# A change to a kernel

A Trainium2 kernel in Tile. Each change is traced through the code before it is run; then its result is given, and at the end why.

## The inputs

From the reference program:

~~~python
D_MODEL = 1024
BATCH = 1
SEQ = 512
DEPTH = 2
DA_HEADS = 4
DA_QK_DIM = 64
DA_V_DIM = 2 * DA_QK_DIM
RET_HEADS = 4
RET_QK_DIM = 64
RET_V_DIM = 64
RET_CHUNK = 128
SC_WIDTH = 256
SC_GROUPS = 4
CONV_W = 3
D_FF = 2816
REL_BUCKETS = 32
REL_MAX_DIST = 128
ROPE_THETA = 10000.0
Q_BLOCK = 128
EPS = 1e-6
N_BRANCH = 3
DA_QK_W = DA_HEADS * 2 * DA_QK_DIM
DA_V_W = DA_HEADS * DA_V_DIM
RET_QK_W = RET_HEADS * RET_QK_DIM
RET_V_W = RET_HEADS * RET_V_DIM
IN_SPLITS = (DA_QK_W, DA_QK_W, DA_V_W,
             RET_QK_W, RET_QK_W, RET_V_W, RET_V_W,
             SC_WIDTH, SC_WIDTH, SC_WIDTH,
             N_BRANCH * D_MODEL)
IN_WIDTH = 2 * DA_QK_W + DA_V_W + 2 * RET_QK_W + 2 * RET_V_W + 3 * SC_WIDTH + N_BRANCH * D_MODEL
kernel_name = "hybrid_gated_diffattn_retention_shortconv"
_drawn_inputs = setup_inputs
def setup_inputs(seed: int = 0) -> dict:
    key = jax.random.key(seed)
    ks = jax.random.split(key, 24)
    f32 = jnp.float32
    nrm = lambda k, shape, s: jax.random.normal(k, shape, f32) * s
    gain = lambda k, shape: 1.0 + 0.05 * jax.random.normal(k, shape, f32)
    return {
        "x": nrm(ks[0], (BATCH, SEQ, D_MODEL), 1.0),
        "rel_bias": nrm(ks[1], (REL_BUCKETS, DA_HEADS), 0.5),
        "norm_mix_g": gain(ks[2], (DEPTH, D_MODEL)),
        "w_in": nrm(ks[3], (DEPTH, D_MODEL, IN_WIDTH), D_MODEL ** -0.5),
        "b_gate": nrm(ks[4], (DEPTH, N_BRANCH * D_MODEL), 0.02),
        "da_q_norm_g": gain(ks[5], (DEPTH, DA_QK_DIM)),
        "da_k_norm_g": gain(ks[6], (DEPTH, DA_QK_DIM)),
        "da_lambda": nrm(ks[7], (DEPTH, 4, DA_QK_DIM), 0.1),
        "da_subln_g": gain(ks[8], (DEPTH, DA_V_DIM)),
        "ret_norm_g": gain(ks[9], (DEPTH, RET_V_DIM)),
        "sc_conv_w": nrm(ks[10], (DEPTH, CONV_W, SC_WIDTH), CONV_W ** -0.5),
        "sc_conv_b": nrm(ks[11], (DEPTH, SC_WIDTH), 0.02),
        "w_branch_da": nrm(ks[12], (DEPTH, DA_V_W, D_MODEL), DA_V_W ** -0.5),
        "w_branch_ret": nrm(ks[13], (DEPTH, RET_V_W, D_MODEL), RET_V_W ** -0.5),
        "w_branch_sc": nrm(ks[14], (DEPTH, SC_WIDTH, D_MODEL), SC_WIDTH ** -0.5),
        "w_out": nrm(ks[15], (DEPTH, D_MODEL, D_MODEL), 0.5 * D_MODEL ** -0.5),
        "norm_ffn_g": gain(ks[16], (DEPTH, D_MODEL)),
        "w_ffn_in": nrm(ks[17], (DEPTH, D_MODEL, 2 * D_FF), D_MODEL ** -0.5),
        "ffn_conv_w": nrm(ks[18], (DEPTH, CONV_W, D_FF), CONV_W ** -0.5),
        "ffn_conv_b": nrm(ks[19], (DEPTH, D_FF), 0.02),
        "w_ffn_out": nrm(ks[20], (DEPTH, D_FF, D_MODEL), 0.5 * D_FF ** -0.5),
    }
def setup_inputs(seed=0):
    import zlib
    import numpy as np
    out = dict(_drawn_inputs(seed))
    spreads = {}
    factors = {'b_gate': 8.0,
     'da_q_norm_g': 3.538,
     'da_k_norm_g': 3.935,
     'da_subln_g': 3.94,
     'ret_norm_g': 4.405,
     'sc_conv_b': 7.136,
     'ffn_conv_b': 7.273}
    for name, (base, spread) in spreads.items():
        noise = np.random.default_rng([zlib.crc32(name.encode()), seed]).standard_normal(out[name].shape)
        drawn = base * np.exp(spread * noise) if base else spread * noise
        out[name] = __import__('jax').numpy.asarray(drawn.astype(out[name].dtype))
    for name, factor in factors.items():
        out[name] = (out[name] * factor).astype(out[name].dtype)
    return out
~~~

## The kernel

This version passes the check below. Lines that stand in the diff are not repeated here, as marked.

~~~python
import math
from contextlib import ExitStack
import numpy as np
import concourse.bass as bass
import concourse.tile as tile
from concourse import mybir
from concourse.masks import make_identity
# ... lines 8 to 13 stand in the diff
PSUM = bass.MemoryType.PSUM
DRAM = bass.MemoryType.DRAM
P = 128
D = 1024
S = 512
DEPTH = 2
KT = D // P
ST = S // P
H = 4
DFF = 2816
FT = DFF // P
GROUPS = (8, 7, 7)
BUCKETS = 32
# ... lines 27 to 38 stand in the diff
    wp = ctx.enter_context(tc.tile_pool(name="wp", bufs=3))
    tp = ctx.enter_context(tc.tile_pool(name="tp", bufs=1))
    sp = ctx.enter_context(tc.tile_pool(name="sp", bufs=4))
    pm = ctx.enter_context(tc.tile_pool(name="pm", bufs=4, space=PSUM))
    pa = ctx.enter_context(tc.tile_pool(name="pa", bufs=4, space=PSUM))
    dr = ctx.enter_context(tc.tile_pool(name="dr", bufs=1, space=DRAM))
# ... lines 45 to 60 stand in the diff
        return pa.tile([P, S], F32, tag="aux", name=name)
    def weights(src, name):
        n = src.shape[1]
        with tc.high_priority():
            raw = wp.tile([P, n], F32, tag="raw", name="raw_" + name, padded_shape=[P, D])
            nc.sync.dma_start(raw, src)
            hi = wp.tile([P, n], F32R, tag="hi", name="hi_" + name, padded_shape=[P, D])
            lo = wp.tile([P, n], F32R, tag="lo", name="lo_" + name, padded_shape=[P, D])
            A.copy(hi, raw)
            V.tensor_tensor(lo, raw, hi.bitcast(F32), ALU.subtract)
        return hi, lo
    def mm3(o, a, b, start, stop):
        T.matmul(o, a[0], b[0], start=start, stop=False)
        T.matmul(o, a[0], b[1], start=False, stop=False)
        T.matmul(o, a[1], b[0], start=False, stop=stop)
    def split(src, hi, lo, g=None):
        if g is None:
            A.copy(hi, src)
            V.tensor_tensor(lo, src, hi.bitcast(F32), ALU.subtract)
        else:
            A.activation(hi, src, AF.Copy, scale=g)
            V.scalar_tensor_tensor(lo, src, g, hi.bitcast(F32), ALU.mult, ALU.subtract)
        return hi, lo
    def split2(src, t, g=None):
        n = src.shape[-1]
        return split(src, t[:, 0, :n], t[:, 1, :n], g)
    ident = cp.tile([P, P], F32, name="ident")
# ... lines 88 to 95 stand in the diff
    pars = []
    for l in range(DEPTH):
        p_ = cp.tile([P, NPAR], F32, name=f"par{l}")
        nc.scalar.dma_start(p_, par[l])
# ... lines 100 to 106 stand in the diff
    rb = cp.tile([BUCKETS + 1, H], F32, name="rb")
    V.memset(rb[BUCKETS : BUCKETS + 1], -BIG)
    nc.scalar.dma_start(rb[:BUCKETS], relb)
    cuts = ((0, 512), (512, 640))
    oh = []
    for a, b in cuts:
        t = temp(f"oh{a}", b - a)[: BUCKETS + 1]
        nc.scalar.dma_start(t, onehot[:, a:b])
        oh.append(t)
    bias_t = cp.tile([P, H, S], F32, name="bias_t")
    for h in range(H):
        rbb = temp(f"rbb{h}", P)[: BUCKETS + 1]
        V.tensor_copy(rbb, rb[:, h : h + 1].broadcast_to([BUCKETS + 1, P]))
        skew = dr.tile([P * 640], F32, name=f"skew{h}")
        for (a, b), o in zip(cuts, oh):
            ps = aux(f"psb{h}_{a}")
            T.matmul(ps[:, : b - a], rbb, o, start=True, stop=True)
            line = temp(f"line{h}_{a}", b - a)
            V.tensor_copy(line, ps[:, : b - a])
            nc.scalar.dma_start(skew.rearrange("(p n) -> p n", n=640)[:, a:b], line)
        src = skew[127 : 127 + 639 * P].rearrange("(p n) -> p n", n=639)
        nc.scalar.dma_start(bias_t[:, h], src[:, :S])
# ... lines 129 to 134 stand in the diff
        ss = temp(f"ss{name}")
        for k in range(KT):
            g = pt[:, which + k : which + k + 1]
            hi = cp.tile([P, S], F32R, tag=f"xh{k}", name=f"xh{k}_{name}")
            lo = cp.tile([P, S], F32R, tag=f"xl{k}", name=f"xl{k}_{name}")
            xg.append(split(x[k], hi, lo, g))
            if k == 0:
                A.activation(ss, x[k], AF.Square)
            else:
                sq = temp(f"sq{k}{name}")
                A.activation(sq, x[k], AF.Square)
                V.tensor_tensor(ss, ss, sq, ALU.add)
        ps = aux(f"pss{name}")
        for st in range(ST):
            T.matmul(ps[:, st : st + 1], ss[:, st * P : (st + 1) * P], ones[:, 0:1], start=True, stop=True)
# ... lines 150 to 162 stand in the diff
        for k, xk in enumerate(xg):
            sl = slice(k * P, (k + 1) * P)
            mm3(ps, (w[0][:, sl], w[1][:, sl]), xk, k == 0, k == len(xg) - 1)
    def rms_cols(sq, n, scale, name):
        ms = small(n, f"ms{name}")
        V.tensor_reduce(ms, sq, AX.X, ALU.add)
# ... lines 169 to 175 stand in the diff
        for st in range(ST):
            T.transpose(ps[:, st * P : (st + 1) * P], src(st), ident)
        return ps
    def conv(dst, padt, wcol, bcol):
        A.activation(dst, padt[:, 2 : S + 2], AF.Identity, bias=bcol, scale=wcol(2))
        V.scalar_tensor_tensor(dst, padt[:, 1 : S + 1], wcol(1), dst, ALU.mult, ALU.add)
        V.scalar_tensor_tensor(dst, padt[:, 0:S], wcol(0), dst, ALU.mult, ALU.add)
    def layer(l):
        pt = pars[l]
        L = f"L{l}"
# ... lines 186 to 192 stand in the diff
        A.activation(ls, ls, AF.Exp)
        nlam = sp.tile([P, 1], F32, tag="nlam", name=f"nlam{L}", bufs=2)
        V.tensor_tensor(nlam, ls[:, 1:2], ls[:, 0:1], ALU.subtract)
        V.tensor_scalar(nlam, nlam, -lam_init, None, ALU.add)
        xg, r, rB = norm_x(l, G_MIX, f"m{L}")
        r2 = small(4, f"r2{L}")
        V.tensor_tensor(r2, r, r, ALU.mult)
        V.tensor_scalar(r2, r2, 1.0 / 64, None, ALU.mult)
        rh = small(4, f"rh{L}")
        V.tensor_scalar(rh, r, 0.5, None, ALU.mult)
        rqk = sp.tile([P, ST, 2, 2], F32, tag="rqk", name=f"rqk{L}", bufs=2)
# ... lines 204 to 221 stand in the diff
                            (hi[:, sl], lo[:, sl]),
                            k == 0,
                            k == KT - 1,
# ... lines 225 to 274 stand in the diff
                qs = slice(i * P, (i + 1) * P)
                z = small(2, f"z{nm}")
                e = []
# ... lines 278 to 310 stand in the diff
                po.rearrange("p (g d) -> p g d", d=P),
# ... lines 312 to 447 stand in the diff
            project(y, ps, w)
            V.scalar_tensor_tensor(x[e], ps, 0.5, x[e], ALU.mult, ALU.add)
        xg, r, rB = norm_x(l, G_FFN, f"f{L}")
        f0 = 0
        for grp, width in enumerate(GROUPS):
            act = []
            for fi in range(width):
                f = f0 + fi
                ps = main(f"pg{f}{L}")
                project(xg, ps, weights(wf[l, 2 * f], f"fg{L}{f}"))
                padt = pads[f % 2]
                V.tensor_tensor(padt[:, 2 : S + 2], ps, rB, ALU.mult)
                c = temp(f"c{f}{L}")
                wc = FF_W + 3 * f
                conv(c, padt, lambda t: pt[:, wc + t : wc + t + 1], pt[:, FF_B + f : FF_B + f + 1])
                th = temp(f"fth{f}{L}")
                A.activation(th, c, AF.Tanh, scale=0.5)
                V.scalar_tensor_tensor(c, th, 1.0, c, ALU.add, ALU.mult)
                ps = main(f"pu{f}{L}")
                project(xg, ps, weights(wf[l, 2 * f + 1], f"fu{L}{f}"))
# ... lines 468 to 479 stand in the diff
                ps = main(f"p2{grp}{d}{L}")
                project(act, ps, w)
                V.scalar_tensor_tensor(x[d], ps, 0.5, x[d], ALU.mult, ALU.add)
                if l == DEPTH - 1 and grp == len(GROUPS) - 1:
                    nc.sync.dma_start(out[:, d], x[d])
            f0 += width
    for l in range(DEPTH):
        layer(l)
def _consts():
    f = np.float32
    onehot = np.zeros((BUCKETS + 1, 640), f)
    half = BUCKETS // 2
    for n in range(640):
        dist = 511 - n
        if dist < 0:
            onehot[BUCKETS, n] = -1.0
            continue
        b = dist
        if dist >= half:
            b = half + int(math.log(dist / half) / math.log(MAX_DIST / half) * (BUCKETS - half))
            b = min(b, BUCKETS - 1)
        onehot[b, n] = -1.0
    inv = (f(10000.0) ** (-np.arange(32, dtype=f) / f(32))).astype(f)
    ang = (np.arange(S, dtype=f)[:, None] * inv[None, :]).astype(f).astype(np.float64)
    cs, sn = np.cos(ang), np.sin(ang)
    table = np.stack([np.concatenate([cs, cs], 1), np.concatenate([-sn, sn], 1)], 0).astype(f)
# ... lines 506 to 534 stand in the diff
    a["w2"] = cols(i["w_ffn_out"], KT)
    par = np.zeros((DEPTH, P, NPAR), np.float32)
    par[:, :, G_MIX : G_MIX + 8] = i["norm_mix_g"].reshape(DEPTH, KT, P).transpose(0, 2, 1)
    par[:, :, G_FFN : G_FFN + 8] = i["norm_ffn_g"].reshape(DEPTH, KT, P).transpose(0, 2, 1)
    par[:, :, B_GATE : B_GATE + 24] = i["b_gate"].reshape(DEPTH, 24, P).transpose(0, 2, 1)
    par[:, :, G_Q] = np.concatenate([i["da_q_norm_g"]] * 2, 1)
    par[:, :, G_K] = np.concatenate([i["da_k_norm_g"]] * 2, 1)
    par[:, :, G_SUB] = i["da_subln_g"]
    par[:, :, G_RET] = np.concatenate([i["ret_norm_g"]] * 2, 1)
    par[:, :, SC_W : SC_W + 6] = i["sc_conv_w"].reshape(DEPTH, 3, 2, P).transpose(0, 3, 2, 1).reshape(DEPTH, P, 6)
    par[:, :, SC_B : SC_B + 2] = i["sc_conv_b"].reshape(DEPTH, 2, P).transpose(0, 2, 1)
    par[:, :, FF_W : FF_W + 66] = i["ffn_conv_w"].reshape(DEPTH, 3, FT, P).transpose(0, 3, 2, 1).reshape(DEPTH, P, 66)
    par[:, :, FF_B : FF_B + 22] = i["ffn_conv_b"].reshape(DEPTH, FT, P).transpose(0, 2, 1)
    a["par"] = par
    a["lamp"] = C(i["da_lambda"])
# ... lines 550 to 556 stand in the diff
    arrays = _layout({k: np.asarray(v) for k, v in inputs.items()})
    nc = _bacc.Bacc("TRN2", target_bir_lowering=False, num_devices=1)
    maps, args = {}, []
    for name in _ORDER:
        a = arrays[name]
        maps[f"in_{name}"] = a
        args.append(nc.dram_tensor(f"in_{name}", a.shape, mybir.dt.from_np(a.dtype), kind="ExternalInput").ap())
    args.append(nc.dram_tensor("out_0", (P, KT, S), F32, kind="ExternalOutput").ap())
    with tile.TileContext(nc) as tc:
        trunk(tc, *args)
    r = _run(nc, [maps], core_ids=[0])
    got = r.results[0]["out_0"]
    return np.ascontiguousarray(got.transpose(1, 0, 2).reshape(D, S).T)[None]
~~~

## The check

Each version is built for the chip and then run in the instruction-level simulator with its race detector on. The run must end, and the outputs must be finite and agree with the reference within bounds. A version can fail by a data race, a semaphore race, a deadlock, NaN or inf, wrong values, a read of memory that it has not written, or a refusal by the build. The simulator fills memory that was never written with NaN and refuses most reads of bytes that still belong to an earlier tile. Tile gives a tile its slot at its first write; tiles of one tag take their slots in the order in which the code first writes them, while other ready work may be reordered; a deadlock over slots is found when the kernel is built.

## Change 1, to the kernel above

~~~diff
--- before.py
+++ after.py
@@ -8,6 +8,7 @@
 from concourse._compat import with_exitstack
 F32 = mybir.dt.float32
 F32R = mybir.dt.float32r
+I32 = mybir.dt.int32
 AF = mybir.ActivationFunctionType
 ALU = mybir.AluOpType
 AX = mybir.AxisListType
@@ -27,12 +28,13 @@
 MAX_DIST = 128
 EPS = 1e-6
 BIG = 1.0e30
-NCH = 5
 NTU = 30
+GAP = 4
+RATIO = 1.0
 G_MIX, G_FFN, B_GATE, G_Q, G_K, G_SUB, G_RET = 0, 8, 16, 40, 41, 42, 43
 SC_W, SC_B, FF_W, FF_B, NPAR = 44, 50, 52, 118, 140
 @with_exitstack
-def trunk(ctx, tc, xT, wn, wt, wb, wo, wf, w2, par, lamp, relb, onehot, mask, rope, gtab, out):
+def trunk(ctx, tc, xT, wr, wh, wt, wda, wret, wsc, wo, wf, w2, par, lamp, relb, onehot, mask, rope, gtab, out):
     nc = tc.nc
     V, A, G, T = nc.vector, nc.scalar, nc.gpsimd, nc.tensor
     cp = ctx.enter_context(tc.tile_pool(name="cp", bufs=1))
@@ -45,16 +47,26 @@
     def temp(name, w=S):
         return tp.tile([P, w], F32, tag="s", name=name, bufs=7, padded_shape=[P, S])
     def gslot(name):
-        return tp.tile([P, S], F32, tag="g", name=name, bufs=6)
-    def pair(tag, bufs):
-        def make(name, w=S):
-            return tp.tile([P, 2, w], F32R, tag=tag, name=name, bufs=bufs, padded_shape=[P, 2, S])
-        return make
-    pairN, pairO, pairA = pair("N", 4), pair("om", 8), pair("aT", 2)
-    def quad(name):
-        return tp.tile([P, 4, S], F32R, tag="Q", name=name, bufs=2)
+        return tp.tile([P, S], F32, tag="g", name=name, bufs=10)
+    def pairN(name):
+        return tp.tile([P, 2, S], F32R, tag="N", name=name, bufs=15)
+    def pairA(name, w=S):
+        return tp.tile([P, 2, w], F32R, tag="aT", name=name, bufs=2, padded_shape=[P, 2, S])
+    def wide(name, dt=F32R):
+        return tp.tile([P, ST, 256], dt, tag="N", name=name, bufs=15)
+    def run(steps):
+        for _ in steps:
+            pass
+    def weave(first, second, n):
+        due = 0.0
+        for _ in first:
+            due += n
+            while due >= 1.0:
+                next(second, None)
+                due -= 1.0
+        run(second)
     def small(n, name):
-        return sp.tile([P, n], F32, tag=f"s{n}", name=name)
+        return sp.tile([P, n], F32, tag=f"s{n}", name=name, bufs=8)
     def main(name):
         return pm.tile([P, S], F32, tag="main", name=name)
     def aux(name):
@@ -88,8 +100,6 @@
     make_identity(nc, ident)
     ones = cp.tile([P, P], F32, name="ones")
     G.memset(ones, 1.0)
-    mhalf = cp.tile([P, 8], F32, name="mhalf")
-    G.memset(mhalf, -0.5)
     x = [cp.tile([P, S], F32, name=f"x{k}") for k in range(KT)]
     for k in range(KT):
         nc.scalar.dma_start(x[k], xT[:, k])
@@ -100,7 +110,7 @@
         pars.append(p_)
     rope_t = cp.tile([P, 2, ST, 64], F32, name="rope_t")
     nc.scalar.dma_start(rope_t, rope)
-    gtab_t = cp.tile([P, 4, ST, 2], F32, name="gtab_t")
+    gtab_t = cp.tile([P, ST, 8], F32, name="gtab_t")
     nc.scalar.dma_start(gtab_t, gtab)
     mask_t = cp.tile([P, P], F32, name="mask_t")
     nc.scalar.dma_start(mask_t, mask)
@@ -129,6 +139,14 @@
     pads = [cp.tile([P, S + 2], F32, name=f"pad{i}") for i in range(2)]
     for t in pads:
         G.memset(t[:, 0:2], 0.0)
+    def rsqrt(f, v, n, name):
+        t = sp.tile([P, n], F32, tag=f"nt{n}", name=f"nt{name}", bufs=2)
+        V.tensor_scalar(t.bitcast(I32), v.bitcast(I32), 1, None, ALU.logical_shift_right)
+        V.tensor_scalar(f.bitcast(I32), t.bitcast(I32), -1.0, float(0x5F3759DF), ALU.mult, ALU.add)
+        for _ in range(3):
+            V.scalar_tensor_tensor(t, f, -0.5, f, ALU.mult, ALU.mult)
+            V.tensor_tensor(t, t, v, ALU.mult)
+            V.scalar_tensor_tensor(f, t, 1.5, f, ALU.add, ALU.mult)
     def norm_x(l, which, name):
         pt = pars[l]
         xg = []
@@ -150,13 +168,13 @@
         ms = small(4, f"ms{name}")
         V.tensor_scalar(ms, ps[:, 0:4], 1.0 / D, EPS, ALU.mult, ALU.add)
         r = sp.tile([P, 4], F32, tag="r", name=f"r{name}", bufs=2)
-        G.tensor_tensor(r, ms, mhalf[:, 0:4], ALU.pow)
+        rsqrt(r, ms, 4, name)
         diag = temp(f"diag{name}")
         for st in range(ST):
             V.tensor_scalar(diag[:, st * P : (st + 1) * P], ident, r[:, st : st + 1], None, ALU.mult)
         pr = aux(f"pr{name}")
         T.matmul(pr, ones, diag, start=True, stop=True)
-        rB = sp.tile([P, S], F32, tag="rB", name=f"rB{name}", bufs=2)
+        rB = sp.tile([P, S], F32, tag="rB", name=f"rB{name}", bufs=1)
         A.copy(rB, pr)
         return xg, r, rB
     def project(xg, ps, w):
@@ -169,7 +187,7 @@
         s = scale if isinstance(scale, float) else scale
         V.tensor_scalar(ms, ms, s, EPS, ALU.mult, ALU.add)
         f = small(n, f"f{name}")
-        G.tensor_tensor(f, ms, mhalf[:, 0:n], ALU.pow)
+        rsqrt(f, ms, n, name)
         return f
     def transposes(src, name):
         ps = aux(name)
@@ -186,7 +204,7 @@
         lam_init = 0.8 - 0.6 * math.exp(-0.3 * l)
         lpt = temp(f"lam{L}", 256).rearrange("p (a d) -> p a d", d=64)
         nc.scalar.dma_start(lpt, lamp[l].partition_broadcast(P))
-        lp = small(128, f"lp{L}").rearrange("p (a d) -> p a d", a=2)
+        lp = temp(f"lp{L}", 128).rearrange("p (a d) -> p a d", a=2)
         V.tensor_tensor(lp, lpt[:, 0::2], lpt[:, 1::2], ALU.mult)
         ls = small(2, f"ls{L}")
         V.tensor_reduce(ls, lp, AX.X, ALU.add)
@@ -204,18 +222,17 @@
         rb_ = r.unsqueeze(2).broadcast_to([P, ST, 2])
         V.tensor_scalar(rqk[:, :, 0], rb_, -0.125, None, ALU.mult)
         V.tensor_scalar(rqk[:, :, 1], rb_, 1.0, None, ALU.mult)
-        rret = sp.tile([P, 4, ST, 2], F32, tag="rret", name=f"rret{L}", bufs=2)
-        for c in range(4):
-            V.tensor_tensor(rret[:, c], gtab_t[:, c], rb_, ALU.mult)
-        def natural(c, evacuate):
-            ps = [main(f"pn{c}{st}{L}") for st in range(ST)]
+        rret = sp.tile([P, ST, 8], F32, tag="rret", name=f"rret{L}", bufs=2)
+        V.tensor_tensor(rret, gtab_t, r.unsqueeze(2).broadcast_to([P, ST, 8]), ALU.mult)
+        def natural(src, w, name, evacuate):
+            ps = [main(f"pn{name}{st}")[:, :w] for st in range(ST)]
             for u in range(4):
-                hi, lo = weights(wn[l, c, u], f"n{L}{c}{u}")
+                hi, lo = weights(src[u], f"n{name}{u}")
                 for st in range(ST):
                     cols = slice(st * P, (st + 1) * P)
                     for j in range(2):
                         k = 2 * u + j
-                        sl = slice(j * S, (j + 1) * S)
+                        sl = slice(j * w, (j + 1) * w)
                         mm3(
                             ps[st],
                             (xg[k][0][:, cols], xg[k][1][:, cols]),
@@ -225,50 +242,64 @@
                         )
                     if u == 3:
                         evacuate(st, ps[st])
-        ret = []
+                yield
+        rr = []
+        g8 = lambda t: t.rearrange("p (g d) -> p g d", d=64)
+        def evacuate_rqk(st, ps):
+            pre = temp(f"pre{st}{L}")
+            V.tensor_tensor(g8(pre), g8(ps), rret[:, st].unsqueeze(2).broadcast_to([P, 8, 64]), ALU.mult)
+            t = gslot(f"rr{st}{L}")
+            tb = temp(f"tb{st}{L}")
+            cs = rope_t[:, 0, st].unsqueeze(1).broadcast_to([P, 8, 64])
+            sn = rope_t[:, 1, st].unsqueeze(1).broadcast_to([P, 8, 64])
+            V.tensor_tensor(g8(t), g8(pre), cs, ALU.mult)
+            V.tensor_tensor(g8(tb)[:, :, 0:32], g8(pre)[:, :, 32:64], sn[:, :, 0:32], ALU.mult)
+            V.tensor_tensor(g8(tb)[:, :, 32:64], g8(pre)[:, :, 0:32], sn[:, :, 32:64], ALU.mult)
+            V.tensor_tensor(t, t, tb, ALU.add)
+            rr.append(t)
+        run(natural(wr[l, 0], S, f"rqk{L}", evacuate_rqk))
+        rv = (wide(f"rvh{L}"), wide(f"rvl{L}"))
+        sg = wide(f"sg{L}", F32)
+        def evacuate_rvg(st, ps):
+            A.activation(sg[:, st], ps[:, 256:512], AF.Tanh, scale=rh[:, st : st + 1])
+            split(ps[:, 0:256], rv[0][:, st], rv[1][:, st], r[:, st : st + 1])
+            V.scalar_tensor_tensor(sg[:, st], sg[:, st], 1.0, ps[:, 256:512], ALU.add, ALU.mult)
+        run(natural(wr[l, 1], S, f"rvg{L}", evacuate_rvg))
+        qkv = [None] * H
         def head_chunk(h):
-            nat = tp.tile([P, ST, 256], F32, tag="N", name=f"nat{h}{L}", bufs=4)
+            nat = wide(f"nat{h}{L}", F32)
             v = pairN(f"v{h}{L}")
-            pre = temp(f"pre{h}{L}")
+            ms = small(16, f"msqk{h}{L}")
             def evacuate(st, ps):
                 nm = f"{h}{st}{L}"
                 sl = slice(st * P, (st + 1) * P)
+                A.copy(nat[:, st], ps[:, 0:256])
                 sq = temp(f"sq{nm}", 256)
                 A.activation(sq, ps[:, 0:256], AF.Square)
-                f = rms_cols(sq.rearrange("p (g d) -> p g d", d=64), 4, r2[:, st : st + 1], f"qk{nm}")
-                V.tensor_tensor(f, f, rqk[:, st].rearrange("p a b -> p (a b)"), ALU.mult)
-                V.tensor_tensor(
-                    nat[:, st].rearrange("p (g d) -> p g d", d=64),
-                    ps[:, 0:256].rearrange("p (g d) -> p g d", d=64),
-                    f.unsqueeze(2).broadcast_to([P, 4, 64]),
-                    ALU.mult,
-                )
                 split(ps[:, 256:384], v[:, 0, sl], v[:, 1, sl], r[:, st : st + 1])
-                V.tensor_tensor(
-                    pre[:, sl].rearrange("p (g d) -> p g d", d=64),
-                    ps[:, 384:512].rearrange("p (g d) -> p g d", d=64),
-                    rret[:, h, st].unsqueeze(2).broadcast_to([P, 2, 64]),
-                    ALU.mult,
-                )
-            natural(h, evacuate)
-            rr = gslot(f"rr{h}{L}")
-            tb = temp(f"tb{h}{L}")
-            v4 = lambda t: t.rearrange("p (s g d) -> p s g d", s=ST, d=64)
-            cs = rope_t[:, 0].unsqueeze(2).broadcast_to([P, ST, 2, 64])
-            sn = rope_t[:, 1].unsqueeze(2).broadcast_to([P, ST, 2, 64])
-            V.tensor_tensor(v4(rr), v4(pre), cs, ALU.mult)
-            V.tensor_tensor(v4(tb)[:, :, :, 0:32], v4(pre)[:, :, :, 32:64], sn[:, :, :, 0:32], ALU.mult)
-            V.tensor_tensor(v4(tb)[:, :, :, 32:64], v4(pre)[:, :, :, 0:32], sn[:, :, :, 32:64], ALU.mult)
-            V.tensor_tensor(rr, rr, tb, ALU.add)
-            ret.append(rr)
-            return nat, v
+                V.tensor_reduce(ms[:, 4 * st : 4 * st + 4], g8(sq), AX.X, ALU.add)
+            qkv[h] = nat, v
+            yield from natural(wh[l, h], 384, f"h{h}{L}", evacuate)
+            m4 = ms.rearrange("p (s g) -> p s g", g=4)
+            V.tensor_tensor(m4, m4, r2.unsqueeze(2).broadcast_to([P, ST, 4]), ALU.mult)
+            V.tensor_scalar(ms, ms, EPS, None, ALU.add)
+            f = small(16, f"fqk{h}{L}")
+            rsqrt(f, ms, 16, f"qk{h}{L}")
+            yield
+            V.tensor_tensor(f, f, rqk.rearrange("p s a b -> p (s a b)"), ALU.mult)
+            n4 = nat.rearrange("p s (g d) -> p (s g) d", d=64)
+            V.tensor_tensor(n4, n4, f.unsqueeze(2).broadcast_to([P, 16, 64]), ALU.mult)
         om = [None] * KT
-        def attention(h, nat, v):
-            qk = quad(f"qk{h}{L}")
+        def attention(h):
+            nat, v = qkv[h]
+            qk = []
             for n, gc in ((0, G_Q), (1, G_K)):
                 ps = transposes(lambda st: nat[:, st, n * P : (n + 1) * P], f"pt{n}{h}{L}")
-                split(ps, qk[:, 2 * n], qk[:, 2 * n + 1], pt[:, gc : gc + 1])
+                qk.append(split2(ps, pairN(f"qk{n}{h}{L}"), pt[:, gc : gc + 1]))
+            q, k = qk
+            yield
             po = aux(f"po{h}{L}")
+            zs = sp.tile([P, 4], F32, tag="zs", name=f"zs{h}{L}", bufs=2)
             for i in range(ST):
                 W = (i + 1) * P
                 nm = f"{h}{i}{L}"
@@ -278,33 +309,37 @@
                 for m in range(2):
                     rows = slice(m * 64, (m + 1) * 64)
                     pS = aux(f"pS{m}{nm}")
-                    mm3(
-                        pS[:, :W],
-                        (qk[rows, 0, qs], qk[rows, 1, qs]),
-                        (qk[rows, 2, :W], qk[rows, 3, :W]),
-                        True,
-                        True,
-                    )
+                    mm3(pS[:, :W], (q[0][rows, qs], q[1][rows, qs]), (k[0][rows, :W], k[1][rows, :W]), True, True)
                     s_ = temp(f"s{m}{nm}", W)
                     mn = small(1, f"mn{m}{nm}")
                     V.tensor_tensor_reduce(s_, pS[:, :W], bias_t[:, h, S - W : S], 1.0, 3.0e38, ALU.add, ALU.min, mn)
                     A.activation(s_, s_, AF.Exp, bias=mn, scale=-1.0, accum_out=z[:, m : m + 1])
                     e.append(s_)
-                V.reciprocal(z, z)
-                V.tensor_tensor(z[:, 1:2], z[:, 1:2], nlam, ALU.mult)
-                V.tensor_scalar(e[1], e[1], z[:, 1:2], None, ALU.mult)
-                V.scalar_tensor_tensor(e[0], e[0], z[:, 0:1], e[1], ALU.mult, ALU.add)
+                yield
+                c = small(2, f"c{nm}")
+                V.reciprocal(c, z)
+                V.tensor_copy(zs[:, i : i + 1], c[:, 0:1])
+                V.scalar_tensor_tensor(c[:, 1:2], c[:, 1:2], nlam, z[:, 0:1], ALU.mult, ALU.mult)
+                V.scalar_tensor_tensor(e[0], e[1], c[:, 1:2], e[0], ALU.mult, ALU.add)
                 pT = aux(f"pT{nm}")
                 for J in range(i + 1):
                     T.transpose(pT[:, J * P : (J + 1) * P], e[0][:, J * P : (J + 1) * P], ident)
                 ah, al = split2(pT[:, :W], pairA(f"aT{nm}"))
+                yield
                 for J in range(i + 1):
                     js = slice(J * P, (J + 1) * P)
                     mm3(po[:, qs], (ah[:, js], al[:, js]), (v[:, 0, js], v[:, 1, js]), J == 0, J == i)
             sq = temp(f"sqo{h}{L}")
             A.activation(sq, po, AF.Square)
-            f = rms_cols(sq.rearrange("p (g d) -> p g d", d=P), 4, 1.0 / P, f"o{h}{L}")
-            V.tensor_scalar(f, f, 1.0 - lam_init, None, ALU.mult)
+            ms = small(4, f"mso{h}{L}")
+            V.tensor_reduce(ms, sq.rearrange("p (g d) -> p g d", d=P), AX.X, ALU.add)
+            V.tensor_tensor(ms, ms, zs, ALU.mult)
+            V.tensor_tensor(ms, ms, zs, ALU.mult)
+            V.tensor_scalar(ms, ms, 1.0 / P, EPS, ALU.mult, ALU.add)
+            f = small(4, f"fo{h}{L}")
+            rsqrt(f, ms, 4, f"o{h}{L}")
+            yield
+            V.scalar_tensor_tensor(f, f, 1.0 - lam_init, zs, ALU.mult, ALU.mult)
             on = temp(f"on{h}{L}")
             V.tensor_tensor(
                 on.rearrange("p (g d) -> p g d", d=P),
@@ -312,136 +347,154 @@
                 f.unsqueeze(2).broadcast_to([P, 4, P]),
                 ALU.mult,
             )
+            yield
             ps = transposes(lambda st: on[:, st * P : (st + 1) * P], f"pto{h}{L}")
-            om[h] = split2(ps, pairO(f"om{h}{L}"), pt[:, G_SUB : G_SUB + 1])
-        c0 = head_chunk(0)
-        c1 = head_chunk(1)
-        attention(0, *c0)
-        c2 = head_chunk(2)
-        attention(1, *c1)
-        c3 = head_chunk(3)
-        attention(2, *c2)
-        rv = quad(f"rv{L}").rearrange("p (a b) s -> p a (b s)", a=2).rearrange("p a (s e) -> p a s e", s=ST)
-        sg = tp.tile([P, ST, 256], F32, tag="N", name=f"sg{L}", bufs=4)
-        def evacuate_ret(st, ps):
-            split(ps[:, 0:256], rv[:, 0, st], rv[:, 1, st], r[:, st : st + 1])
-            A.activation(sg[:, st], ps[:, 256:512], AF.Tanh, scale=rh[:, st : st + 1])
-            V.scalar_tensor_tensor(sg[:, st], sg[:, st], 1.0, ps[:, 256:512], ALU.add, ALU.mult)
-        natural(4, evacuate_ret)
-        attention(3, *c3)
-        for p in range(2):
-            kn = split2(ret[2 + p], pairN(f"kn{p}{L}"))
-            rT = quad(f"rT{p}{L}")
-            for n, c in ((0, p), (1, 2 + p)):
-                ps = transposes(lambda st: ret[c][:, st * P : (st + 1) * P], f"ptr{c}{L}")
-                split(ps, rT[:, 2 * n], rT[:, 2 * n + 1])
-            es = slice(p * P, (p + 1) * P)
-            pR = aux(f"pR{p}{L}")
-            for n in range(1, ST):
-                for m in range(n):
-                    ms_ = slice(m * P, (m + 1) * P)
-                    mm3(
-                        pR[:, (n - 1) * P : n * P],
-                        (kn[0][:, ms_], kn[1][:, ms_]),
-                        (rv[:, 0, m, es], rv[:, 1, m, es]),
-                        m == 0,
-                        m == n - 1,
+            om[h] = split2(ps, pairN(f"om{h}{L}"), pt[:, G_SUB : G_SUB + 1])
+        def retention():
+            kn = (wide(f"knh{L}"), wide(f"knl{L}"))
+            for st in range(ST):
+                split(rr[st][:, 256:512], kn[0][:, st], kn[1][:, st])
+            for p in range(2):
+                rT = []
+                for c in (p, 2 + p):
+                    ps = transposes(lambda st: rr[st][:, c * P : (c + 1) * P], f"ptr{c}{L}")
+                    rT.append(split2(ps, pairN(f"rT{c}{L}")))
+                rq, rk = rT
+                yield
+                es = slice(p * P, (p + 1) * P)
+                pR = aux(f"pR{p}{L}")
+                for n in range(1, ST):
+                    for m in range(n):
+                        ms_ = slice(m * P, (m + 1) * P)
+                        mm3(
+                            pR[:, (n - 1) * P : n * P],
+                            (kn[0][:, m, es], kn[1][:, m, es]),
+                            (rv[0][:, m, es], rv[1][:, m, es]),
+                            m == 0,
+                            m == n - 1,
+                        )
+                R = split2(pR[:, : 3 * P], pairA(f"R{p}{L}", 3 * P))
+                yield
+                po = aux(f"por{p}{L}")
+                for hh in range(2):
+                    h = 2 * p + hh
+                    rows = slice(hh * 64, (hh + 1) * 64)
+                    pS = aux(f"pS{h}{L}")
+                    for n in range(ST):
+                        ns = slice(n * P, (n + 1) * P)
+                        mm3(
+                            pS[:, ns],
+                            (rk[0][rows, ns], rk[1][rows, ns]),
+                            (rq[0][rows, ns], rq[1][rows, ns]),
+                            True,
+                            True,
+                        )
+                    d_ = temp(f"rd{h}{L}")
+                    V.tensor_tensor(
+                        d_.rearrange("p (n i) -> p n i", n=ST),
+                        pS.rearrange("p (n i) -> p n i", n=ST),
+                        mask_t.unsqueeze(1).broadcast_to([P, ST, P]),
+                        ALU.mult,
                     )
-            R = split2(pR[:, : 3 * P], pairA(f"R{p}{L}", 3 * P))
-            po = aux(f"por{p}{L}")
-            for hh in range(2):
-                h = 2 * p + hh
-                rows = slice(hh * 64, (hh + 1) * 64)
-                pS = aux(f"pS{h}{L}")
-                for n in range(ST):
-                    ns = slice(n * P, (n + 1) * P)
-                    mm3(
-                        pS[:, ns],
-                        (rT[rows, 2, ns], rT[rows, 3, ns]),
-                        (rT[rows, 0, ns], rT[rows, 1, ns]),
-                        True,
-                        True,
-                    )
-                d_ = temp(f"rd{h}{L}")
+                    PT = split2(d_, pairA(f"PT{h}{L}"))
+                    hs = slice(h * 64, (h + 1) * 64)
+                    yield
+                    for n in range(ST):
+                        ns = slice(n * P, (n + 1) * P)
+                        o = po[:, n * P + hh * 64 : n * P + (hh + 1) * 64]
+                        mm3(o, (PT[0][:, ns], PT[1][:, ns]), (rv[0][:, n, hs], rv[1][:, n, hs]), True, n == 0)
+                        if n:
+                            cs = slice((n - 1) * P + hh * 64, (n - 1) * P + (hh + 1) * 64)
+                            mm3(o, (rq[0][rows, ns], rq[1][rows, ns]), (R[0][rows, cs], R[1][rows, cs]), False, True)
+                pov = po.rearrange("p (g d) -> p g d", d=64)
+                sq = temp(f"sqr{p}{L}")
+                sqv = sq.rearrange("p (g d) -> p g d", d=64)
+                A.activation(sqv, pov, AF.Square)
+                f = rms_cols(sqv, 8, 1.0 / 64, f"r{p}{L}")
+                yield
+                fv = f.rearrange("p (n a) -> p n a", a=2)
+                V.tensor_tensor(fv, fv, rh.unsqueeze(2).broadcast_to([P, ST, 2]), ALU.mult)
+                on = temp(f"onr{p}{L}")
                 V.tensor_tensor(
-                    d_.rearrange("p (n i) -> p n i", n=ST),
-                    pS.rearrange("p (n i) -> p n i", n=ST),
-                    mask_t.unsqueeze(1).broadcast_to([P, ST, P]),
-                    ALU.mult,
+                    on.rearrange("p (g d) -> p g d", d=64), pov, f.unsqueeze(2).broadcast_to([P, 8, 64]), ALU.mult
                 )
-                PT = split2(d_, pairA(f"PT{h}{L}"))
-                hs = slice(h * 64, (h + 1) * 64)
-                for n in range(ST):
-                    ns = slice(n * P, (n + 1) * P)
-                    o = po[:, n * P + hh * 64 : n * P + (hh + 1) * 64]
-                    mm3(o, (PT[0][:, ns], PT[1][:, ns]), (rv[:, 0, n, hs], rv[:, 1, n, hs]), True, n == 0)
-                    if n:
-                        cs = slice((n - 1) * P + hh * 64, (n - 1) * P + (hh + 1) * 64)
-                        mm3(o, (rT[rows, 0, ns], rT[rows, 1, ns]), (R[0][rows, cs], R[1][rows, cs]), False, True)
-            pov = po.rearrange("p (g d) -> p g d", d=64)
-            sq = temp(f"sqr{p}{L}")
-            sqv = sq.rearrange("p (g d) -> p g d", d=64)
-            A.activation(sqv, pov, AF.Square)
-            f = rms_cols(sqv, 8, 1.0 / 64, f"r{p}{L}")
-            fv = f.rearrange("p (n a) -> p n a", a=2)
-            V.tensor_tensor(fv, fv, rh.unsqueeze(2).broadcast_to([P, ST, 2]), ALU.mult)
-            on = temp(f"onr{p}{L}")
-            V.tensor_tensor(
-                on.rearrange("p (g d) -> p g d", d=64), pov, f.unsqueeze(2).broadcast_to([P, 8, 64]), ALU.mult
-            )
-            onv = on.rearrange("p (n e) -> p n e", n=ST)
-            V.tensor_tensor(onv, onv, sg[:, :, es], ALU.mult)
-            ps = transposes(lambda st: on[:, st * P : (st + 1) * P], f"ptor{p}{L}")
-            om[4 + p] = split2(ps, pairO(f"omr{p}{L}"), pt[:, G_RET : G_RET + 1])
+                onv = on.rearrange("p (n e) -> p n e", n=ST)
+                V.tensor_tensor(onv, onv, sg[:, :, es], ALU.mult)
+                yield
+                ps = transposes(lambda st: on[:, st * P : (st + 1) * P], f"ptor{p}{L}")
+                om[4 + p] = split2(ps, pairN(f"omr{p}{L}"), pt[:, G_RET : G_RET + 1])
         def proj_T(u, name):
             w = weights(wt[l, u], f"t{L}{u}")
             ps = main(f"pt{name}")
             project(xg, ps, w)
             return ps
-        for j in range(2):
+        def shortconv(j):
             ev = []
             for b in (1, 2, 0):
-                e = temp(f"sc{b}{j}{L}")
+                if ev:
+                    yield
+                e = gslot(f"sc{b}{j}{L}")
                 V.tensor_tensor(e, proj_T(2 * b + j, f"sc{b}{j}{L}"), rB, ALU.mult)
                 ev.append(e)
             padt = pads[j]
             V.tensor_tensor(padt[:, 2 : S + 2], ev[0], ev[1], ALU.mult)
-            y = temp(f"scy{j}{L}")
+            y = gslot(f"scy{j}{L}")
             wc = SC_W + 3 * j
             conv(y, padt, lambda t: pt[:, wc + t : wc + t + 1], pt[:, SC_B + j : SC_B + j + 1])
             V.tensor_tensor(y, y, ev[2], ALU.mult)
-            om[6 + j] = split2(y, pairO(f"oms{j}{L}"))
-        bh = small(24, f"bh{L}")
+            om[6 + j] = split2(y, pairN(f"oms{j}{L}"))
+        bh = sp.tile([P, 24], F32, tag="bh", name=f"bh{L}", bufs=1)
         V.tensor_scalar(bh, pt[:, B_GATE : B_GATE + 24], 0.5, None, ALU.mult)
-        def results(names):
-            out_ = [pairN(n) for n in names[:4]]
-            for n in range(4, len(names), 2):
-                q = quad(names[n])
-                out_ += [q[:, 0:2], q[:, 2:4]]
-            return out_
-        ys = None
+        def gate(b, d):
+            j = b * KT + d
+            t = gslot(f"gt{j}{L}")
+            V.tensor_tensor(t, proj_T(6 + j, f"g{j}{L}"), rB, ALU.mult)
+            A.activation(t, t, AF.Tanh, bias=bh[:, j : j + 1], scale=0.5)
+            return t
+        def branch(t, d, b, w, ks, mats):
+            ps = main(f"pb{d}{b}{L}")
+            for n, k in enumerate(ks):
+                sl = slice(k * P, (k + 1) * P)
+                mm3(ps, (w[0][:, sl], w[1][:, sl]), mats[n], n == 0, n == len(ks) - 1)
+            V.scalar_tensor_tensor(t, t, 1.0, ps, ALU.add, ALU.mult)
+        acc = [None] * KT
+        def side(b, src, mats):
+            for d in range(KT):
+                t = gate(b, d)
+                yield
+                if d % 2 == 0:
+                    w = weights(src[l, d // 2], f"b{b}{L}{d}")
+                branch(t, d, b, w, range(2 * (d % 2), 2 * (d % 2) + 2), mats())
+                if acc[d] is None:
+                    acc[d] = t
+                else:
+                    V.tensor_tensor(acc[d], acc[d], t, ALU.add)
+                yield
+        def chain():
+            yield from retention()
+            for h in range(H):
+                yield from attention(h)
+        def filler():
+            yield from head_chunk(0)
+            for j in range(2):
+                yield from shortconv(j)
+                yield
+            s2 = side(2, wsc, lambda: om[6:8])
+            s1 = side(1, wret, lambda: om[4:6])
+            for h in range(1, H):
+                for _ in range(GAP):
+                    next(s2, None)
+                    yield
+                yield from head_chunk(h)
+            yield from s2
+            yield from s1
+        weave(chain(), filler(), RATIO)
         y = []
         for d in range(KT):
-            gates = []
-            for b in range(3):
-                j = b * KT + d
-                t = gslot(f"gt{j}{L}")
-                V.tensor_tensor(t, proj_T(6 + j, f"g{j}{L}"), rB, ALU.mult)
-                A.activation(t, t, AF.Tanh, bias=bh[:, j : j + 1], scale=0.5)
-                gates.append(t)
-            w = weights(wb[l, d], f"b{L}{d}")
-            if d % 2 == 0 and d >= 4:
-                yq = quad(f"y{d}{L}")
-            yt = pairN(f"y{d}{L}") if d < 4 else yq[:, 2 * (d % 2) : 2 * (d % 2) + 2]
-            for b, ks in ((0, range(0, 4)), (1, range(4, 6)), (2, range(6, 8))):
-                ps = main(f"pb{d}{b}{L}")
-                for k in ks:
-                    sl = slice(k * P, (k + 1) * P)
-                    mm3(ps, (w[0][:, sl], w[1][:, sl]), om[k], k == ks[0], k == ks[-1])
-                V.scalar_tensor_tensor(gates[b], gates[b], 1.0, ps, ALU.add, ALU.mult)
-            V.tensor_tensor(gates[0], gates[0], gates[1], ALU.add)
-            V.tensor_tensor(gates[0], gates[0], gates[2], ALU.add)
-            y.append(split2(gates[0], yt))
+            t = gate(0, d)
+            branch(t, d, 0, weights(wda[l, d], f"bd{L}{d}"), range(4), om[0:4])
+            V.tensor_tensor(t, acc[d], t, ALU.add)
+            y.append(split2(t, pairN(f"y{d}{L}")))
         for e in range(KT):
             w = weights(wo[l, e], f"o{L}{e}")
             ps = main(f"po{e}{L}")
@@ -468,12 +521,7 @@
                 u = temp(f"u{f}{L}")
                 V.tensor_tensor(u, ps, rB, ALU.mult)
                 V.tensor_tensor(u, u, c, ALU.mult)
-                if grp == 1:
-                    if fi >= 4 and fi % 2 == 0:
-                        aq = quad(f"act{f}{L}")
-                    at = pairN(f"act{f}{L}") if fi < 4 else aq[:, 2 * (fi % 2) : 2 * (fi % 2) + 2]
-                else:
-                    at = pairO(f"act{f}{L}")
+                at = pairN(f"act{f}{L}")
                 act.append(split2(u, at))
             for d in range(KT):
                 w = weights(w2[l, d, :, f0 * P : (f0 + width) * P], f"w2{L}{grp}{d}")
@@ -506,29 +554,32 @@
     rope = np.ascontiguousarray(table.reshape(2, ST, P, 64).transpose(2, 0, 1, 3))
     mask = (np.arange(P)[None, :] >= np.arange(P)[:, None]).astype(f)
     pos = np.arange(S, dtype=np.float64)
-    gtab = np.zeros((P, 4, ST, 2), f)
+    gtab = np.zeros((P, ST, 4, 2), f)
     for c in range(4):
         for b in range(2):
             g = np.float64(np.log1p(-(2.0 ** (-5.0 - (2 * (c % 2) + b)))))
             col = np.exp(g * pos) if c < 2 else np.exp(-g * pos) / 8.0
-            gtab[:, c, :, b] = col.reshape(ST, P).T
-    return onehot, mask, rope, gtab
+            gtab[:, :, c, b] = col.reshape(ST, P).T
+    return onehot, mask, rope, gtab.reshape(P, ST, 8)
 def _layout(i):
     C = np.ascontiguousarray
     def cols(w, n):
         L, kk, _ = w.shape
         return C(w.reshape(L, kk // P, P, n, P).transpose(0, 3, 2, 1, 4)).reshape(L, n, P, kk)
     w_in = i["w_in"]
-    ret = [w_in[:, :, 1536 + c * P : 1536 + (c + 1) * P] for c in range(4)]
-    nat = []
-    for h in range(H):
-        nat += [w_in[:, :, o + h * P : o + (h + 1) * P] for o in (0, 512, 1024)] + [ret[h]]
-    nat = np.concatenate(nat + [w_in[:, :, 2048:2560]], 2)
+    nat = np.concatenate([w_in[:, :, o + h * P : o + (h + 1) * P] for h in range(H) for o in (0, 512, 1024)], 2)
+    def rows(w, n, width):
+        return C(w.reshape(DEPTH, 4, 2, P, n, width).transpose(0, 4, 1, 3, 2, 5)).reshape(DEPTH, n, 4, P, 2 * width)
+    def two(w):
+        return C(cols(w, KT).reshape(DEPTH, 4, 2, P, 256).transpose(0, 1, 3, 2, 4)).reshape(DEPTH, 4, P, 512)
     a = {}
     a["xT"] = C(i["x"][0].T.reshape(KT, P, S).transpose(1, 0, 2))
-    a["wn"] = C(nat.reshape(DEPTH, 4, 2, P, NCH, S).transpose(0, 4, 1, 3, 2, 5)).reshape(DEPTH, NCH, 4, P, 2 * S)
+    a["wr"] = rows(w_in[:, :, 1536:2560], 2, S)
+    a["wh"] = rows(nat, H, 384)
     a["wt"] = cols(w_in[:, :, 2560:], NTU)
-    a["wb"] = cols(np.concatenate([i["w_branch_da"], i["w_branch_ret"], i["w_branch_sc"]], 1), KT)
+    a["wda"] = cols(i["w_branch_da"], KT)
+    a["wret"] = two(i["w_branch_ret"])
+    a["wsc"] = two(i["w_branch_sc"])
     a["wo"] = cols(i["w_out"], KT)
     wf = i["w_ffn_in"].reshape(DEPTH, KT, P, 2, FT, P).transpose(0, 4, 3, 2, 1, 5)
     a["wf"] = C(wf).reshape(DEPTH, 2 * FT, P, KT * P)
@@ -550,7 +601,7 @@
     a["relb"] = C(i["rel_bias"])
     a["onehot"], a["mask"], a["rope"], a["gtab"] = _consts()
     return a
-_ORDER = ["xT", "wn", "wt", "wb", "wo", "wf", "w2", "par", "lamp", "relb", "onehot", "mask", "rope", "gtab"]
+_ORDER = ["xT", "wr", "wh", "wt", "wda", "wret", "wsc", "wo", "wf", "w2", "par", "lamp", "relb", "onehot", "mask", "rope", "gtab"]
 def kernel(**inputs):
     import concourse.bacc as _bacc
     from concourse.bass_utils import run_bass_kernel_spmd as _run
~~~

### Trace

1. Inventory, in diff order.
- `I32` added; `NCH` removed; `GAP`, `RATIO` added; new DRAM arguments `wr wh wda wret wsc` replace `wn wb`.
- Pools: "g" 6→10, "N" 15 slots of 4096 B, tags "om" and "Q" gone, small tags 8 deep, `rB` and `bh` one slot each.
- `mhalf` and the Pool `pow` give way to `rsqrt` on Vector. `gtab_t` and `rret` become `[P, ST, 8]`.
- `natural` becomes a generator of width `w`. Retention q/k and v/gate are computed first.
- `head_chunk`, `attention`, `retention`, `shortconv`, `side` become generators joined by `weave`. `acc` holds gate sums.
- Host layouts: `rows`, `two`, `gtab`, `_ORDER`.

2. `rsqrt`. A right shift by 1 on an int32 view is a raw-bit operation, which the Trainium skill's page on DVE scalar operands calls exact on the 32-bit lane. The next instruction computes -1.0*t + 1597463007 in fp32. The integers are near 5e8, above 2^24, so they round by tens of units. Does this spoil the seed? Those units are mantissa units of a float guess, negligible beside its roughly 3% error. The loop does t = -0.5*f*f, t *= v, f = (t+1.5)*f, which is Newton; three trips give 0.03 → 2e-3 → 5e-6 → rounding. `v` is at least EPS, hence positive. All bytes of `t` and `f` are written before they are read.

3. Weave order. `due` gains 1.0 per chain step, so the order is C1,F1,C2,F2,... Retention yields 6 times per `p`: C1..C12. Each attention yields 1+8+1+1=11 times: C13..C23, C24..C34, C35..C45, C46..C56.
Filler: head 0 takes F1..F5 and finishes in F6; shortconv 0 F6..F8; shortconv 1 F9..F11; side-2 steps F12..F15; head 1 F16..F20, finished in F21; head 2 F25..F29, finished in F30; head 3 F34..F38, finished in F39; side 2 ends F42; side 1 F43..F58.

4. Does an attention read `nat` before its scaling? attention(1) starts in C24 after F23, and head 1 ended in F21. attention(2) starts in C35, head 2 ended in F30. attention(3) starts in C46, head 3 ended in F39. attention(0) starts in C13, head 0 ended in F6. `om[6:8]` is complete in F11 and first used in F13. `om[4:6]` is complete in C13 and first used in F44. `om[0:4]` is used only after the weave. No None is met.

5. Tag "N", 15 slots. Before the weave: rvh, rvl, sg = 3. C1 adds kn (2) and rT (2) = 7; F4 adds nat0, v0 = 9. C5 ends the first rT = 7. C7 adds om4 and two rT = 10. C8 ends kn = 8, F8 adds om6 = 9. C11 ends rT and rv = 5, F11 adds om7 = 6, C12 ends sg = 5. C13: om5, q, k = 8 while nat0 lives. F19 with nat1, v1: 9. F28: om 5, v1, q, k, nat2, v2 = 10. F37: om 6, v2, q, k, nat3, v3 = 11. Final loop: om0..3 plus up to 8 `y` = 12. The FFN needs 8. Below 15 throughout.

6. Tag "g", 10 slots. `rr` is 4; its last reads are the p=1 transposes in C7. F6 makes 5; F7 and F8 bring the shortconv set to 4. Then `acc` grows to 8, one transient gate in side 1 makes 9, and the final loop holds 8+1=9. Closed.

7. Tag "aT", 2 slots. `R` lives C2..C5. PT for hh=0 is made in C3 and last read in C4 before PT for hh=1 is written: 2 at most. Attention makes aT one at a time. Closed.

8. PSUM. `natural` keeps all 4 "main" tiles over its yields. Does the chain take "main" meanwhile? Retention and attention call only `aux`; shortconv, gates and branches sit in the same filler and run after the evacuation at `u == 3`. "aux" holds `po` across yields plus pS, pT or transposes, within 4; the filler uses none. 4+4 banks is the full eight.

9. Accumulation. `start=True` clears bits over the bank. `po[:, qs]` groups run one after another and each is closed by `J == i`; in `por` each `o` group closes before the next starts; work woven between goes to other banks. Partial sums in `main` persist over yields, but no other group touches those banks. The K=128 group start and K=64 continuation in `por` differ in row extent but write one region in queue order; a 128-row matmul occupies all row groups, so it cannot run beside the 64-row one.

10. Weights, 3 slots each. side(2) keeps `w` from br(even) through gate(odd) to br(odd): 2 live. `GAP`=4 ends exactly after br(odd), so no head chunk intervenes. Tag "s" holds e0, e1 or `on` across yields plus one or two transient temps, under 7. Small(4): r2, rh long-lived plus ms and f = 4 of 8. `zs` 2, nt 2 used inside one call. `rB` and `bh`: the next writer comes after the last read in code order.

11. Attention algebra. c1 = z0*nlam/z1, so e0+c1*e1 is z0 times the former matrix. Mean square is multiplied by zs twice, then EPS is added; the final factor is rsqrt*(1-lam_init)*zs. Equal to the old result. Since the exponent's largest value is 1, z ≥ 1.

12. QK scaling. The 16 columns are s*4+g; `rqk` flattened is (s a b), a=0 for q, matching `nat` groups q,q,k,k. r2 broadcasts over g. Scale agrees. Writing `nat` in place has identical input and output patterns.

13. Layouts. `rows` gives (DEPTH, n, 4, P, 2*width), matching `slice(j*w,(j+1)*w)`: 768 or 1024 columns, within D. Columns 1536:2560 are q,k | v,g; groups are c*2+b as in `gtab`. `kn[:, m, es]` takes k pair p, and `rr` chunks `p`, `2+p` are q and k. `two` stores two d's of 256 each; `range(2*(d%2), ...)` selects the right half. `_ORDER` matches the signature.

14. SBUF sum, small tiles rounded to 32 B. cp: 512+512+16384+1152+2048+128+512+32+8192+4160+32768 = 66400. wp: 9*4096 = 36864. tp: 14336+20480+61440+8192 = 104448. sp: 1536 (smalls)+256 (nt)+64+64+128+256+64+96+2048 = 4512. Total 212224 against about 212,800, about 600 B free. The former version summed to 211200. It fits by count, though any further builder reserve above that would break it.

15. Operand legality. Pool no longer computes these values; every new two-tensor Vector operation has at most one PSUM input (`sg` with ps, `pov` with f). PSUM reads at columns 256 and 384 are aligned.

16. Weighing. No ordering, slot or index fault was found. The riskiest accesses are the late reads of `nat` by `attention(h)`, closed by the counts in step 4, and the 15-slot "N" tag, closed in step 5. The remaining risk is the narrow space total and the integer seed in `rsqrt`. The forecast is a pass.

Verdict before the run: it passes the check (chance of passing: 84 in 100).

### Result

The version passed the check.

## Why change 1 passed

A near version deadlocked:

~~~text
DeadlockException: Deadlock detected!
Tile fo0L0_1727 (needed by I-1730, InstTensorScalarPtr from kernel.py::144) is waiting for a slot of tag 's4' of pool 'sp' (bufs=4); all of that tag's slots are held by mso0L0_1722, nto0L0_1728, r2L0_267, zs0L0_1331.
Tile hi_nh2L02_1941 (needed by I-1943, InstTensorCopy from kernel.py::80) is waiting for a slot of tag 'hi' of pool 'wp' (bufs=3); all of that tag's slots are held by hi_b2L02_1742, hi_nh2L00_1851, hi_nh2L01_1891.
Tile raw_b2L04_2146 (needed by I-2147, InstDMACopy from kernel.py::77) is waiting for a slot of tag 'raw' of pool 'wp' (bufs=3); all of that tag's slots are held by raw_nh2L02_1939, raw_nh2L03_1980, raw_tL026_2087.
[cut]
~~~

From that version to this one:

~~~diff
--- before.py
+++ after.py
@@ -42,5 +42,6 @@
     tp = ctx.enter_context(tc.tile_pool(name="tp", bufs=1))
     sp = ctx.enter_context(tc.tile_pool(name="sp", bufs=4))
-    pm = ctx.enter_context(tc.tile_pool(name="pm", bufs=8, space=PSUM))
+    pm = ctx.enter_context(tc.tile_pool(name="pm", bufs=4, space=PSUM))
+    pa = ctx.enter_context(tc.tile_pool(name="pa", bufs=4, space=PSUM))
     dr = ctx.enter_context(tc.tile_pool(name="dr", bufs=1, space=DRAM))
     def temp(name, w=S):
@@ -66,9 +67,9 @@
         run(second)
     def small(n, name):
-        return sp.tile([P, n], F32, tag=f"s{n}", name=name)
+        return sp.tile([P, n], F32, tag=f"s{n}", name=name, bufs=8)
     def main(name):
-        return pm.tile([P, S], F32, tag="ps", name=name)
+        return pm.tile([P, S], F32, tag="main", name=name)
     def aux(name):
-        return pm.tile([P, S], F32, tag="ps", name=name)
+        return pa.tile([P, S], F32, tag="aux", name=name)
     def weights(src, name):
         n = src.shape[1]
@@ -140,5 +141,5 @@
         G.memset(t[:, 0:2], 0.0)
     def rsqrt(f, v, n, name):
-        t = small(n, f"nt{name}")
+        t = sp.tile([P, n], F32, tag=f"nt{n}", name=f"nt{name}", bufs=2)
         V.tensor_scalar(t.bitcast(I32), v.bitcast(I32), 1, None, ALU.logical_shift_right)
         V.tensor_scalar(f.bitcast(I32), t.bitcast(I32), -1.0, float(0x5F3759DF), ALU.mult, ALU.add)
@@ -299,5 +300,5 @@
             yield
             po = aux(f"po{h}{L}")
-            zs = small(4, f"zs{h}{L}")
+            zs = sp.tile([P, 4], F32, tag="zs", name=f"zs{h}{L}", bufs=2)
             for i in range(ST):
                 W = (i + 1) * P
@@ -443,5 +444,5 @@
             V.tensor_tensor(y, y, ev[2], ALU.mult)
             om[6 + j] = split2(y, pairN(f"oms{j}{L}"))
-        bh = small(24, f"bh{L}")
+        bh = sp.tile([P, 24], F32, tag="bh", name=f"bh{L}", bufs=1)
         V.tensor_scalar(bh, pt[:, B_GATE : B_GATE + 24], 0.5, None, ALU.mult)
         def gate(b, d):
~~~

The tightest place was the four-column statistics tag `s4` (16 bytes per partition), when `attention(0)` normalises its output. The near version put `r2`, `ms`, the `rsqrt` scratch, `zs` and `f` all in it, with 4 slots. Its message names the holders `r2L0`, `zs0L0`, `mso0L0` and `nto0L0`, and the waiting tile `fo0L0`.

None of the four can go. `rsqrt` still needs `t` and `v` to form `f`. `zs` is read after it in `V.scalar_tensor_tensor(f, f, 1.0 - lam_init, zs, ...)`. `r2` is still to be read by `head_chunk(2)` and `head_chunk(3)`, which the weave finishes later in code order, and whose `sq` tiles take tag "s" slots after `on0`, which needs `fo0`; `head_chunk(1)` has already read it, in F20. The `hi` and `raw` waits are likely consequences.

In the passing version the scratch has tag `nt4` and `zs` has tag `zs`, 2 slots each, and `small` has `bufs=8`. At that point `s4` holds `r2`, `mso0` and `fo0`: 3 of 8. The separate tags alone would fit 4 slots by this count (not run). The rule, a first write waits when all of its tag's slots are held by tiles that still have readers to come, comes from the message and the stated slot rule.

On a chip. No chip run of this version is shown, and a pass in the simulator leaves that open.

The trace in hindsight. The forecast was right. Step 10 decided it: it counts `s4` and gives `nt` and `zs` their own slots. One false figure there: "r2, rh long-lived plus ms and f = 4 of 8". `rh` is last read in C12 (`V.tensor_tensor(fv, fv, rh...)`), and `attention(0)` writes `fo0` in C22, so the count is 3; the near message likewise lists no `rh`. Two slips of detail change nothing: in step 11 it is the exponential whose largest value is 1 (the exponent's is 0), and in step 15 the new evacuations start no PSUM read at column 384, since the `ps[:, 384:512]` read was removed. Recounting the woven steps, the "N" count stays within 12, and the "g" peak of 9 and the sums 212224 and 211200 come out the same. The pass settles step 14's doubt about the room, and, under the simulator only, step 2's about the rounded integer seed.

To carry over. When generators are woven and a scratch tile is added inside a helper, count per tag every tile live at each first write in the helper, its output's included, with the long-lived tiles that a later woven piece still reads, against `bufs`.
